# Rescheduling of the PEER top-k, row-fetch and gate-multiply steps around the expert score groups, and of the closing fetch and normalise steps

A Trainium2 kernel in Tile, reviewed for correctness before it was run.

## The reference

~~~python
import math
import jax, jax.numpy as jnp
from jax import lax
import numpy as np
D_MODEL = 1024
BATCH = 1
SEQ = 256
DEPTH = 1
D_SSM = D_MODEL // 2
SSM_GROUP = 16
SSM_GROUPS = D_SSM // SSM_GROUP
SSM_STATE = 64
SSM_DT_MIN = 0.001
SSM_DT_MAX = 0.1
N_HEADS = 8
HEAD_DIM = 64
D_ATT = N_HEADS * HEAD_DIM
ROT_DIM = HEAD_DIM // 4
ROPE_THETA = 500000.0
MOBA_BLOCK = 256
MOBA_TOPK = 3
Q_CHUNK = 128
D_IN = D_SSM + 3 * D_ATT + 2 * D_MODEL
PEER_HEADS = 8
PEER_KEYS = 128
PEER_EXPERTS = PEER_KEYS * PEER_KEYS
PEER_QDIM = 256
PEER_HALF = PEER_QDIM // 2
PEER_TOPK = 16
PEER_CHUNK = 128
D_PLE = 256
EPS = 1e-6
NEG = -1e30
kernel_name = "hybrid_s5_moba_peer_block"
def rmsnorm(x, g):
    x32 = x.astype(jnp.float32)
    y = x32 * lax.rsqrt(jnp.mean(x32 * x32, axis=-1, keepdims=True) + EPS)
    return (y * g.astype(jnp.float32)).astype(x.dtype)
def rotary_tables(positions):
    inv_freq = ROPE_THETA ** (-jnp.arange(0, ROT_DIM, 2, dtype=jnp.float32) / ROT_DIM)
    ang = positions.astype(jnp.float32)[..., None] * inv_freq
    return jnp.cos(ang)[:, None], jnp.sin(ang)[:, None]
def apply_partial_rope(t, cos, sin):
    half = ROT_DIM // 2
    t32 = t[..., :ROT_DIM].astype(jnp.float32)
    t1, t2 = t32[..., :half], t32[..., half:]
    rot = jnp.concatenate([t1 * cos - t2 * sin, t2 * cos + t1 * sin], axis=-1).astype(t.dtype)
    return jnp.concatenate([rot, t[..., ROT_DIM:]], axis=-1)
def s5_mixer(u, log_dt, a_re, a_im, b_re, b_im, c_re, c_im, d_skip, w_glu):
    f32 = jnp.float32
    Bsz, S, _ = u.shape
    u32 = u.astype(f32)
    ut = u32.reshape(Bsz, S, SSM_GROUPS, SSM_GROUP).transpose(1, 0, 2, 3)
    dt = jnp.exp(log_dt.astype(f32))[:, None]
    ar, ai = a_re.astype(f32), a_im.astype(f32)
    mag = jnp.exp(dt * ar)
    abar_re, abar_im = mag * jnp.cos(dt * ai), mag * jnp.sin(dt * ai)
    den = ar * ar + ai * ai
    nr, ni = abar_re - 1.0, abar_im
    f_re = (nr * ar + ni * ai) / den
    f_im = (ni * ar - nr * ai) / den
    br, bi = b_re.astype(f32), b_im.astype(f32)
    bb_re = f_re[..., None] * br - f_im[..., None] * bi
    bb_im = f_re[..., None] * bi + f_im[..., None] * br
    xin_re = jnp.einsum('sbgc,gnc->sbgn', ut, bb_re)
    xin_im = jnp.einsum('sbgc,gnc->sbgn', ut, bb_im)
    a_s_re = jnp.broadcast_to(abar_re[None, None], (S, 1, SSM_GROUPS, SSM_STATE))
    a_s_im = jnp.broadcast_to(abar_im[None, None], (S, 1, SSM_GROUPS, SSM_STATE))
    def combine(e1, e2):
        a1r, a1i, b1r, b1i = e1
        a2r, a2i, b2r, b2i = e2
        return (a2r * a1r - a2i * a1i,
                a2r * a1i + a2i * a1r,
                a2r * b1r - a2i * b1i + b2r,
                a2r * b1i + a2i * b1r + b2i)
    _, _, h_re, h_im = lax.associative_scan(combine, (a_s_re, a_s_im, xin_re, xin_im), axis=0)
    y = (jnp.einsum('sbgn,gcn->bsgc', h_re, c_re.astype(f32))
         - jnp.einsum('sbgn,gcn->bsgc', h_im, c_im.astype(f32)))
    y = y.reshape(Bsz, S, D_SSM) + d_skip.astype(f32) * u32
    y = jax.nn.gelu(y)
    y = y * jax.nn.sigmoid(y @ w_glu.astype(f32))
    return y.astype(u.dtype)
def moba_attention(q, k, v):
    f32 = jnp.float32
    Bsz, H, S, hd = q.shape
    nb = -(-S // MOBA_BLOCK)
    pad = nb * MOBA_BLOCK - S
    kp = jnp.pad(k, ((0, 0), (0, 0), (0, pad), (0, 0)))
    vp = jnp.pad(v, ((0, 0), (0, 0), (0, pad), (0, 0)))
    kb = kp.reshape(Bsz, H, nb, MOBA_BLOCK, hd)
    vb = vp.reshape(Bsz, H, nb, MOBA_BLOCK, hd)
    kmean = jnp.mean(kb.astype(f32), axis=3)
    qblk = jnp.arange(S) // MOBA_BLOCK
    gate = jnp.einsum('bhsd,bhnd->bhsn', q.astype(f32), kmean)
    past = jnp.arange(nb)[None, :] < qblk[:, None]
    gate = jnp.where(past, gate, NEG)
    k_sel = min(MOBA_TOPK, nb)
    _, sel = lax.top_k(gate, k_sel)
    sel_ok = sel < qblk[:, None]
    nc = S // Q_CHUNK
    scale = hd ** -0.5
    h_idx = jnp.arange(H)[:, None, None]
    def chunk(i):
        b = i // nc
        start = (i % nc) * Q_CHUNK
        qc = lax.dynamic_slice(q, (b, 0, start, 0), (1, H, Q_CHUNK, hd))[0]
        selc = lax.dynamic_slice(sel, (b, 0, start, 0), (1, H, Q_CHUNK, k_sel))[0]
        okc = lax.dynamic_slice(sel_ok, (b, 0, start, 0), (1, H, Q_CHUNK, k_sel))[0]
        kb_b = lax.dynamic_index_in_dim(kb, b, 0, keepdims=False)
        vb_b = lax.dynamic_index_in_dim(vb, b, 0, keepdims=False)
        kg = kb_b[h_idx, selc]
        vg = vb_b[h_idx, selc]
        own = (start // MOBA_BLOCK) * MOBA_BLOCK
        k_own = lax.dynamic_slice(kp, (b, 0, own, 0), (1, H, MOBA_BLOCK, hd))[0]
        v_own = lax.dynamic_slice(vp, (b, 0, own, 0), (1, H, MOBA_BLOCK, hd))[0]
        qpos = start + jnp.arange(Q_CHUNK)
        kpos = own + jnp.arange(MOBA_BLOCK)
        s_sel = jnp.einsum('hqd,hqjkd->hqjk', qc, kg).astype(f32) * scale
        s_sel = jnp.where(okc[..., None], s_sel, NEG).reshape(H, Q_CHUNK, k_sel * MOBA_BLOCK)
        s_own = jnp.einsum('hqd,hkd->hqk', qc, k_own).astype(f32) * scale
        s_own = jnp.where(kpos[None, :] <= qpos[:, None], s_own, NEG)
        probs = jax.nn.softmax(jnp.concatenate([s_sel, s_own], axis=-1), axis=-1).astype(v.dtype)
        p_sel = probs[..., :k_sel * MOBA_BLOCK].reshape(H, Q_CHUNK, k_sel, MOBA_BLOCK)
        p_own = probs[..., k_sel * MOBA_BLOCK:]
        return (jnp.einsum('hqjk,hqjkd->hqd', p_sel, vg)
                + jnp.einsum('hqk,hkd->hqd', p_own, v_own))
    out = lax.map(chunk, jnp.arange(Bsz * nc))
    return out.reshape(Bsz, nc, H, Q_CHUNK, hd).transpose(0, 2, 1, 3, 4).reshape(Bsz, H, S, hd)
def peer_ffn(h, w_q, keys1, keys2, u_tab, v_tab):
    f32 = jnp.float32
    Bsz, S, D = h.shape
    q = (h @ w_q).astype(f32).reshape(Bsz, S, PEER_HEADS, 2, PEER_HALF)
    s1 = jnp.einsum('bshd,hnd->bshn', q[..., 0, :], keys1.astype(f32))
    s2 = jnp.einsum('bshd,hnd->bshn', q[..., 1, :], keys2.astype(f32))
    v1, i1 = lax.top_k(s1, PEER_TOPK)
    v2, i2 = lax.top_k(s2, PEER_TOPK)
    cand = (v1[..., :, None] + v2[..., None, :]).reshape(Bsz, S, PEER_HEADS, PEER_TOPK * PEER_TOPK)
    top, flat = lax.top_k(cand, PEER_TOPK)
    e1 = jnp.take_along_axis(i1, flat // PEER_TOPK, axis=-1)
    e2 = jnp.take_along_axis(i2, flat % PEER_TOPK, axis=-1)
    experts = e1 * PEER_KEYS + e2
    gates = jax.nn.softmax(top, axis=-1).astype(h.dtype)
    T = Bsz * S
    nct = T // PEER_CHUNK
    hf = h.reshape(nct, PEER_CHUNK, D)
    ef = experts.reshape(nct, PEER_CHUNK, PEER_HEADS, PEER_TOPK)
    gf = gates.reshape(nct, PEER_CHUNK, PEER_HEADS, PEER_TOPK)
    def chunk(args):
        hc, ec, gc = args
        act = jax.nn.gelu(jnp.einsum('td,thkd->thk', hc, u_tab[ec]))
        return jnp.einsum('thk,thkd->td', gc * act, v_tab[ec])
    return lax.map(chunk, (hf, ef, gf)).reshape(Bsz, S, D)
def setup_inputs(seed: int = 0) -> dict:
    key = jax.random.key(seed)
    ks = jax.random.split(key, 32)
    nrm = lambda k, shape, s: jax.random.normal(k, shape, jnp.float32) * s
    L = DEPTH
    n_idx = jnp.arange(SSM_STATE, dtype=jnp.float32)
    return {
        "x": nrm(ks[0], (BATCH, SEQ, D_MODEL), 1.0),
        "p": nrm(ks[1], (DEPTH, BATCH, SEQ, D_PLE), 1.0),
        "positions": jnp.broadcast_to(jnp.arange(SEQ, dtype=jnp.int32), (BATCH, SEQ)),
        "g_mix": 1.0 + nrm(ks[2], (L, D_MODEL), 0.01),
        "w_in": nrm(ks[3], (L, D_MODEL, D_IN), D_MODEL ** -0.5),
        "ssm_log_dt": jax.random.uniform(ks[4], (L, SSM_GROUPS), jnp.float32,
                                         math.log(SSM_DT_MIN), math.log(SSM_DT_MAX)),
        "ssm_a_re": -0.5 + nrm(ks[5], (L, SSM_GROUPS, SSM_STATE), 0.01),
        "ssm_a_im": math.pi * n_idx + nrm(ks[6], (L, SSM_GROUPS, SSM_STATE), 0.01),
        "ssm_b_re": nrm(ks[7], (L, SSM_GROUPS, SSM_STATE, SSM_GROUP), (2 * SSM_GROUP) ** -0.5),
        "ssm_b_im": nrm(ks[8], (L, SSM_GROUPS, SSM_STATE, SSM_GROUP), (2 * SSM_GROUP) ** -0.5),
        "ssm_c_re": nrm(ks[9], (L, SSM_GROUPS, SSM_GROUP, SSM_STATE), SSM_STATE ** -0.5),
        "ssm_c_im": nrm(ks[10], (L, SSM_GROUPS, SSM_GROUP, SSM_STATE), SSM_STATE ** -0.5),
        "ssm_d": nrm(ks[11], (L, D_SSM), 1.0),
        "ssm_w_glu": nrm(ks[12], (L, D_SSM, D_SSM), D_SSM ** -0.5),
        "w_proj_ssm": nrm(ks[13], (L, D_SSM, D_MODEL), D_SSM ** -0.5),
        "w_proj_att": nrm(ks[14], (L, D_ATT, D_MODEL), D_ATT ** -0.5),
        "w_out": nrm(ks[15], (L, D_MODEL, D_MODEL), D_MODEL ** -0.5),
        "g_ffn": 1.0 + nrm(ks[16], (L, D_MODEL), 0.01),
        "peer_w_q": nrm(ks[17], (L, D_MODEL, PEER_HEADS * PEER_QDIM), D_MODEL ** -0.5),
        "peer_keys1": nrm(ks[18], (L, PEER_HEADS, PEER_KEYS, PEER_HALF), PEER_HALF ** -0.5),
        "peer_keys2": nrm(ks[19], (L, PEER_HEADS, PEER_KEYS, PEER_HALF), PEER_HALF ** -0.5),
        "peer_u": nrm(ks[20], (L, PEER_EXPERTS, D_MODEL), D_MODEL ** -0.5),
        "peer_v": nrm(ks[21], (L, PEER_EXPERTS, D_MODEL), PEER_HEADS ** -0.5),
        "g_ple": 1.0 + nrm(ks[22], (L, D_MODEL), 0.01),
        "ple_w_gate": nrm(ks[23], (L, D_MODEL, D_MODEL), D_MODEL ** -0.5),
        "ple_w_proj": nrm(ks[24], (L, D_PLE, D_MODEL), D_PLE ** -0.5),
        "g_final": 1.0 + nrm(ks[25], (D_MODEL,), 0.01),
    }
def reference(x, p, positions, g_mix, w_in, ssm_log_dt, ssm_a_re, ssm_a_im, ssm_b_re, ssm_b_im,
              ssm_c_re, ssm_c_im, ssm_d, ssm_w_glu, w_proj_ssm, w_proj_att, w_out, g_ffn,
              peer_w_q, peer_keys1, peer_keys2, peer_u, peer_v, g_ple, ple_w_gate, ple_w_proj,
              g_final):
    Bsz, S, _ = x.shape
    cos, sin = rotary_tables(positions)
    splits = [D_SSM, D_SSM + D_ATT, D_SSM + 2 * D_ATT, D_SSM + 3 * D_ATT, D_SSM + 3 * D_ATT + D_MODEL]
    def heads(t):
        return t.reshape(Bsz, S, N_HEADS, HEAD_DIM).transpose(0, 2, 1, 3)
    for i in range(DEPTH):
        h = rmsnorm(x, g_mix[i])
        z = h @ w_in[i]
        u_ssm, q, k, v, z_ga, z_gb = jnp.split(z, splits, axis=-1)
        y_a = s5_mixer(u_ssm, ssm_log_dt[i], ssm_a_re[i], ssm_a_im[i], ssm_b_re[i], ssm_b_im[i],
                       ssm_c_re[i], ssm_c_im[i], ssm_d[i], ssm_w_glu[i]) @ w_proj_ssm[i]
        qh = apply_partial_rope(heads(q), cos, sin)
        kh = apply_partial_rope(heads(k), cos, sin)
        att = moba_attention(qh, kh, heads(v))
        y_b = att.transpose(0, 2, 1, 3).reshape(Bsz, S, D_ATT) @ w_proj_att[i]
        merged = jax.nn.sigmoid(z_ga) * y_a + jax.nn.sigmoid(z_gb) * y_b
        x = x + merged @ w_out[i]
        x = x + peer_ffn(rmsnorm(x, g_ffn[i]), peer_w_q[i], peer_keys1[i], peer_keys2[i],
                         peer_u[i], peer_v[i])
        e = p[i] @ ple_w_proj[i]
        x = x + jax.nn.sigmoid(rmsnorm(x, g_ple[i]) @ ple_w_gate[i]) * e
    return rmsnorm(x, g_final)
_drawn_inputs = setup_inputs
def setup_inputs(seed=0):
    import zlib
    import numpy as np
    out = dict(_drawn_inputs(seed))
    spreads = {}
    factors = {'g_mix': 6.325,
     'ssm_a_re': 64.0,
     'ssm_b_re': 3.071,
     'ssm_b_im': 2.937,
     'ssm_c_re': 2.905,
     'ssm_c_im': 2.888,
     'g_ffn': 21.697,
     'g_ple': 64.0,
     'g_final': 31.542}
    for name, (base, spread) in spreads.items():
        noise = np.random.default_rng([zlib.crc32(name.encode()), seed]).standard_normal(out[name].shape)
        drawn = base * np.exp(spread * noise) if base else spread * noise
        out[name] = __import__('jax').numpy.asarray(drawn.astype(out[name].dtype))
    for name, factor in factors.items():
        out[name] = (out[name] * factor).astype(out[name].dtype)
    return out
~~~

## The kernel before

This version passed the check below.

Parts that the change does not touch are left out, as marked.

~~~python
from contextlib import ExitStack
import numpy as np
import concourse.bass as bass
import concourse.tile as tile
from concourse import mybir
from concourse.masks import make_identity
from concourse._compat import with_exitstack
F32 = mybir.dt.float32
F32R = mybir.dt.float32r
F16 = mybir.dt.float16
BF16 = mybir.dt.bfloat16
I32 = mybir.dt.int32
U32 = mybir.dt.uint32
AF = mybir.ActivationFunctionType
ALU = mybir.AluOpType
AX = mybir.AxisListType
PSUM = bass.MemoryType.PSUM
P = 128
T = 256
NT = T // P
D = 1024
DC = D // P
EPS = 1e-6
NEG = -1e30
HD = 64
NH = 8
ROT = 16
NG = 16
NE = 128
TOPK = 16
NCAND = 50
PW = 1024
W0 = 64
W1 = 96
ZEV = 'dve'
TAB_ACT = True
LEAD = 6
WBUFS = 9
RMS_AT = 6
BW_AT = 4.5
TAB_AT = [-3, 6.5, 13.0, 23.5]
X_AT = [8.0, 11.5, 13.51, 15.51, 20.01, 22.01, 23.51, 25.51]
Y_AT = [12.5, 15.5, 20.0, 22.0, 23.5, 25.5, 28.5, 30.5]
TURN_AT = [12.5, 15.5]
A_AT = [17, 20, 22.5, 25]
A_TURN = 3.5
A_OUT = 6.0
G_AT = [26.0, 30.5]
TAIL = 'gpppgp'
NB = 8
TI = 4
NG_ = NB // TI
GSCALE = 2.0 ** 14
SEG = 4
QKV = 'CAA'
V_LEAD = 2
RING = 18
GRP = NE // 4
DOTS_BY = 40
ROWS_FROM = 46
LATE = 32
NP = [P, P - LATE]
CHOSEN_BY = 23
Q_BY = 70
LATE_EVERY = 4
TOPK_BY = 21
ROWS_BY = [0, 0, 1, 3, 10, 17, 24, 31] + [31 + (n + 1) * (NE - DOTS_BY - 31) // (GRP - 8) for n in range(GRP - 8)]
X_BY = [6, 14, 22, 30]
E_BY = [80, 90]
LISTS0 = {g: (4 * (g - 8) // 3, 4 * (g - 7) // 3) for g in range(8, 20)}
CHOOSE0 = {17: 0, 20: 1}
CAND_ROWS = [(0, 1, 16), (1, 1, 8), (2, 1, 5), (3, 1, 4), (4, 1, 3), (5, 3, 2), (8, 8, 1)]
SM = {}
_o = 0
for _n, _w in (("g_mix", 8), ("g_ffn", 8), ("g_ple", 8), ("g_final", 8), ("ssm_d", 4), ("a_re", 16),
               ("a_im", 16), ("log_dt", 16), ("b_re", 256), ("b_im", 256), ("c_re", 256), ("c_im", 256)):
    SM[_n] = (_o, _w)
    _o += _w
SMW = _o
@with_exitstack
def block_kernel(ctx, tc, xT_d, xn_d, small_d, pos_d, pT_d, w_in_d, glu_d, pssm_d, patt_d, wout_d, wq_d,
                 keys_d, u_d, urow_d, v_d, gate_d, pproj_d, gfin_d, out_d):
    nc = tc.nc
    const = ctx.enter_context(tc.tile_pool(name="const", bufs=1))
    act = ctx.enter_context(tc.tile_pool(name="act", bufs=1))
    st_s = ExitStack()
    stream = st_s.enter_context(tc.tile_pool(name="stream", bufs=3, reuse_waits="tile"))
    ident = const.tile([P, P], F32, name="ident")
    make_identity(nc, ident)
    rst2 = const.tile([P, NT], F32, name="rst2")
    ones = const.tile([P, P], F32, name="ones")
    nc.gpsimd.memset(ones, 1.0)
    mhalf = const.tile([P, NT], F32, name="mhalf")
    nc.gpsimd.memset(mhalf, -0.5)
    gains = const.tile([P, 36], F32, name="gains")
    nc.scalar.dma_start(gains, small_d[:, :36])
    posi = const.tile([P, NT], I32, name="posi")
    nc.gpsimd.dma_start(posi, pos_d)
    ssm_w = []
    def sm(n):
        o, w = SM[n]
        return gains[:, o:o + w] if o < 36 else ssm_w[0][:, o - 36:o - 36 + w]
    def fetch(src_d):
        nat = stream.tile([P, PW], F32, name="nat", tag="w", bufs=WBUFS)
# ... lines 105 to 110 left out
    class Norm:
        def __init__(self, psp, tmp, src, tag, cb=3, eng=None):
            self.psp, self.tmp, self.src, self.tag, self.cb = psp, tmp, src, tag, cb
            self.eng = eng or nc.gpsimd
            if src is not None:
                self.ss = psp.tile([P, 512], F32, name="ss_" + tag, tag="C", bufs=cb)
        def add(self, sq, first, last):
            for t in range(NT):
                nc.tensor.matmul(self.ss[:, t:t + 1], sq[:, t * P:(t + 1) * P], ones[:, 0:1],
                                 start=first and t == 0, stop=last and t == NT - 1)
        def chunk(self, c):
            sq = self.tmp.tile([P, T], F32, name="sq" if c else "sqa")
            nc.scalar.activation(sq, self.src[:, c, :], AF.Square)
            if c == 0:
                self.acc = sq
            elif c < DC - 1:
                self.eng.tensor_tensor(self.acc, self.acc, sq, ALU.add)
            else:
                self.add(self.acc, True, False)
                self.add(sq, False, True)
        def rstd(self, r, rb=None):
            tmp = self.tmp
            with tc.high_priority():
                v = tmp.tile([P, NT], F32, name="rv")
                nc.vector.tensor_scalar(v, self.ss[:, :NT], 1.0 / D, EPS, ALU.mult, ALU.add)
                rs = tmp.tile([P, NT], F32, name="rs")
# ... lines 137 to 142 left out
                pb = self.psp.tile([P, 512], F32, name="rb_" + self.tag, tag="C", bufs=self.cb)
                for t in range(NT):
                    dg = tmp.tile([P, P], F32, name="dg")
# ... lines 146 to 148 left out
    def gain(src, gname, dst):
        g = sm(gname)
        for c in range(DC):
            if c % 2:
                nc.vector.tensor_scalar(dst[:, c, :], src[:, c, :], g[:, c:c + 1], None, ALU.mult)
            else:
                nc.scalar.activation(dst[:, c, :], src[:, c, :], AF.Copy, scale=g[:, c:c + 1])
    def sincos(pool, shape, ang, tag):
        MAGIC = 12582912.0
# ... lines 158 to 161 left out
        k = pool.tile(shape, F32, name="k_" + tag)
        nc.vector.tensor_scalar(k, ang, 1.0 / (2 * np.pi), MAGIC, ALU.mult, ALU.add)
        nc.vector.tensor_scalar(k, k, MAGIC, None, ALU.subtract)
        r = pool.tile(shape, F32, name="r_" + tag)
# ... lines 166 to 168 left out
        PI = float(np.nextafter(np.float32(np.pi), np.float32(0)))
        nc.vector.tensor_scalar(r, r, PI, -PI, ALU.min, ALU.max)
        s = pool.tile(shape, F32, name="s_" + tag)
        nc.scalar.activation(s, r, AF.Sin)
        c = pool.tile(shape, F32, name="c_" + tag)
# ... lines 174 to 177 left out
    with ExitStack() as p1:
        ph1 = p1.enter_context(tc.tile_pool(name="ph1", bufs=1))
        tmp = p1.enter_context(tc.tile_pool(name="tmp", bufs=2))
        psp = p1.enter_context(tc.tile_pool(name="ps1", bufs=3, space=PSUM))
        def bank(tag, name):
            return psp.tile([P, 512], F32, name=name, tag=tag, bufs=2 if tag == "A" else 3)
        hT = act.tile([P, DC, T], F32, name="hT", tag="h")
        first = stream.tile([P, PW], F32, name="nat", tag="w", bufs=WBUFS)
        nc.sync.dma_start(first[:, :512], w_in_d[0][:, :512])
        xT = act.tile([P, DC, T], F32, name="xT", tag="x")
        for c in range(0, DC, 2):
            nc.sync.dma_start(xT[:, c:c + 2, :], xT_d[:, c:c + 2, :])
            if c == 2:
# ... lines 191 to 206 left out
        u_s = ph1.tile([P, 4, T], F32, name="u_s")
        ups = [bank("AABB"[k], "up") for k in range(4)]
        rstd = ph1.tile([P, NT], F32, name="rstd")
        rbc = ph1.tile([P, T], F32, name="rbc")
        nm = Norm(psp, tmp, None, "mix")
        nm.ss = ph1.tile([P, NT], F32, name="ssx")
        ssq = ph1.tile([P, NT, SEG], F32, name="ssq")
        xn = ph1.tile([P, NT, D], F32, name="xn", tag="g0")
# ... lines 215 to 217 left out
        xs = ph1.tile([P, w], F32, name="xs", tag="g1")
# ... lines 219 to 223 left out
        s1 = p1.enter_context(tc.tile_pool(name="ssm_s", bufs=1))
        ssm_w.append(s1.tile([P, SMW - 36], F32, name="ssm_w"))
        nc.gpsimd.dma_start(ssm_w[0][:, :48], small_d[:, 36:84])
        nc.sync.dma_start(ssm_w[0][:, 48:], small_d[:, 84:])
        def st(name):
            return s1.tile([P, NG], F32, name=name)
# ... lines 230 to 252 left out
        bblk = ph1.tile([P, 2, NG, 2, 16], F32, name="bblk", tag="ys")
        cblk = s1.tile([P, 2, NG, 2, 16], F32, name="cblk")
# ... lines 255 to 260 left out
        mm = ph1.tile([P, 4, NG, 16], F32, name="mm", tag="yl")
# ... lines 262 to 274 left out
        bw = s1.tile([P, 2, 4, P], F32, name="bw")
# ... lines 276 to 282 left out
        MAGIC = 12582912.0
# ... lines 284 to 289 left out
        tii = s1.tile([P, T], I32, name="tii")
        nc.gpsimd.iota(tii, pattern=[[1, T]], base=0, channel_multiplier=0)
        tio = s1.tile([P, T], F32, name="tio")
        nc.vector.tensor_copy(tio, tii)
        hpi = s1.tile([P, 1], F32, name="hpi")
        nc.gpsimd.memset(hpi, float(np.pi / 2))
        ec = s1.tile([P, NG, T], F32, name="ec")
        es = s1.tile([P, NG, T], F32, name="es")
        def tables(k):
            km = s1.tile([P, 4, T], F32, name="km")
            an = s1.tile([P, 4, T], F32, name="an")
# ... lines 301 to 321 left out
        rp = p1.enter_context(tc.tile_pool(name="rope", bufs=1))
        posf = rp.tile([P, NT], F32, name="posf")
        nc.vector.tensor_copy(posf, posi)
        ang = rp.tile([P, NT, 8], F32, name="ang")
# ... lines 326 to 328 left out
        ssp = p1.enter_context(tc.tile_pool(name="ssm_p", bufs=2))
        gat = [ph1.tile([P, DC, T], F32, name=f"gat{i}", tag=f"g{i}") for i in range(2)]
        y_s = ph1.tile([P, 4, T], F32, name="y_s", tag="ys")
        pairs = {}
        def ssm_in(n):
            k, pr = n // 2, n % 2
            g0 = 2 * n
            wc = ssp.tile([P, 2, 2, T], F32, name="wc")
            ws = ssp.tile([P, 2, 2, T], F32, name="ws")
# ... lines 338 to 350 left out
            gt = ssp.tile([P, 2, 2, T], F32, name="gt", bufs=1)
# ... lines 352 to 378 left out
        qk = [ph1.tile([P, NT, 512], F32, name=f"qk{i}", tag=f"n{i}") for i in range(2)]
        v_sb = ph1.tile([P, NT, 512], F32, name="v_sb", tag="b4")
        qkT = ph1.tile([P, 2, 4, T], F32, name="qkT", tag="b8")
        nats = {}
        def nat_piece(w, i, pc):
# ... lines 384 to 401 left out
            r1, r2, r3, r4 = (rp.tile([P, NT, NH, 8], F32, name=f"rt{i}") for i in range(4))
# ... lines 403 to 418 left out
        atp = p1.enter_context(tc.tile_pool(name="att_p", bufs=2))
        cmask = s1.tile([P, P], BF16, name="cmask")
        ident16 = s1.tile([P, P], BF16, name="ident16")
# ... lines 422 to 425 left out
        ath = ph1.tile([P, 4, T], F32, name="at", tag="n0")
        heads = {}
        def att_scores(m):
            sc = atp.tile([P, 2, 3, P], F32, name="scs")
            mx = atp.tile([P, NT, 2], F32, name="mx")
            sm_ = atp.tile([P, NT, 2], F32, name="sum")
# ... lines 432 to 449 left out
        def att_turn(m):
            sc = heads[m]
            heads[m] = []
            for r in range(2):
# ... lines 454 to 456 left out
                pts = atp.tile([P, 3 * P], F32, name="pts")
# ... lines 458 to 483 left out
        sgl = ph1.tile([P, 4, T], F32, name="sgl", tag="b8")
# ... lines 485 to 547 left out
        hn = act.tile([P, DC, T], F32, name="hn", tag="h")
        gf = sm("g_ffn")
        for c in range(DC):
            pc = take()
            ps = bank("A", "wop")
            mm_T(ps, pc, 8, P, 0, gat[0])
            nc.vector.scalar_tensor_tensor(xT[:, c, :], ps[:, :T], 0.5, xT[:, c, :], ALU.mult, ALU.add)
            if c % 2 == 0:
                nc.vector.tensor_scalar(hn[:, c, :], xT[:, c, :], gf[:, c:c + 1], None, ALU.mult)
            else:
                nc.scalar.activation(hn[:, c, :], xT[:, c, :], AF.Copy, scale=gf[:, c:c + 1])
            nm.chunk(c)
        nm.rstd(rst2)
    st_s.close()
    EW = NE - W0
    iot4 = const.tile([P, P, TI], F16, name="iot4")
    e1T = const.tile([P, T], F16, name="e1T")
    e2T = const.tile([P, T], F16, name="e2T")
    gTh = const.tile([P, P], F16, name="gTh")
    gTl = const.tile([P, P], F16, name="gTl")
    pg_s = ExitStack()
    psG = pg_s.enter_context(tc.tile_pool(name="psG", bufs=2, space=PSUM, reuse_waits="tile"))
    dense = ctx.enter_context(tc.tile_pool(name="dense", bufs=1, side="right", reuse_waits="tile"))
    gate1 = dense.tile([P, P], F32, name="gate1")
    rowU = dense.tile([P, P], I32, name="rowU")
    rowV = dense.tile([P, P], I32, name="rowV")
    dots = dense.tile([P, P], F32, name="dots")
    sa_s = ExitStack()
    hx = sa_s.enter_context(tc.tile_pool(name="hx", bufs=1, side="right", reuse_waits="tile"))
    h1n = hx.tile([P, D], F32, name="h1n")
    sA = sa_s.enter_context(tc.tile_pool(name="sA", bufs=1, side="right", reuse_waits="tile"))
    SA = sA.tile([P, W0, P], F32, name="SA")
    sB = ctx.enter_context(tc.tile_pool(name="sB", bufs=1, reuse_waits="tile"))
    SB = sB.tile([P, W1 - W0, P], F32, name="SB")
    ps_s = ExitStack()
    psX = ps_s.enter_context(tc.tile_pool(name="psX", bufs=2, space=PSUM, reuse_waits="tile"))
    psS = ps_s.enter_context(tc.tile_pool(name="psS", bufs=2, space=PSUM, reuse_waits="tile"))
    S_ = [SA, SB, None]
    S_AT = [0, W0, W1, NE]
# ... lines 587 to 591 left out
    def fetch_dense(src_d):
        nat = dense.tile([P, PW], F32, name="dn", tag="ring", bufs=RING)
        nc.sync.dma_start(nat, src_d)
        return nat
    def fetch_rows(src_d, rows):
        sel = dense.tile([P, D], F32, name="sel", tag="ring", bufs=RING)
        nc.gpsimd.indirect_dma_start(out=sel, out_offset=None, in_=src_d,
                                     in_offset=bass.IndirectOffsetOnAxis(ap=rows, axis=0))
        return sel
    pe = [None]
    def in_turn():
        return tc.issue_after(pe[0].ins) if pe[0] is not None else ExitStack()
    def turn_h():
        for h in range(2):
            ps = psX.tile([P, 512], F32, name="h1p", tag="X")
            with in_turn():
                for i in range(4):
                    pe[0] = nc.tensor.transpose(ps[:, i * P:(i + 1) * P], hn[:, 4 * h + i, P:], ident)
            nc.scalar.activation(h1n[:, h * 512:(h + 1) * 512], ps, AF.Copy, scale=rst2[:, 1:2])
    turned_s = []
    def s_turn():
        g, sn = turned_s.pop(0)
        pt = psS.tile([P, 512], F32, name="pt", tag="T")
        with in_turn():
            for q in range(4):
                pe[0] = nc.tensor.transpose(pt[:, q * P:(q + 1) * P], sn[:, q * P:(q + 1) * P], ident)
        nc.scalar.activation(s_slots(4 * g, 4), pt.rearrange("p (q t) -> p q t", q=4), AF.Copy)
    def s_group(g):
        ps = psS.tile([P, 512], F32, name="sp", tag="S")
        for i in range(4):
            w = fetch_dense(u_d[4 * g + i]).rearrange("p (k n) -> p k n", k=2)
            with in_turn():
                for k in range(2):
                    c = 2 * i + k
                    pe[0] = nc.tensor.matmul(ps, hn[:, c, :P], w[:, k, :], start=(c == 0), stop=(c == DC - 1))
        sn = hx.tile([P, 512], F32, name="sn", bufs=2)
        nc.scalar.activation(sn, ps, AF.Gelu_apprx_tanh, scale=rst2[:, 0:1])
        if turned_s:
            s_turn()
# ... lines 631 to 634 left out
    with tc.tile_pool(name="topk", bufs=1, reuse_waits="tile") as tk:
        keys = tk.tile([P, 16, P], F32, name="keys")
        nc.scalar.dma_start(keys, keys_d)
        ioi = tk.tile([P, P], I32, name="ioi")
        nc.gpsimd.iota(ioi, pattern=[[1, P]], base=0, channel_multiplier=0)
        nc.vector.tensor_copy(iot4, ioi.unsqueeze(2).to_broadcast([P, P, TI]))
        HH = NH // 2
        cst = tk.tile([P, 3, TOPK, HH], F16, name="cst")
        o = last = row = 0
        for i0, ni_, nj in CAND_ROWS:
            for a in range(ni_):
                for n, x in enumerate((o, last, row)):
                    nc.gpsimd.memset(cst[:, n, row], float(x))
                o, last, row = o + nj, nj, row + 1
        v1s = [tk.tile([P, 16, TOPK], F32, name=f"v1{t}") for t in range(NT)]
        ixs = [tk.tile([P, 16, TOPK], U32, name=f"ix{t}") for t in range(NT)]
        ens = [tk.tile([P, 2, P], F32, name=f"en{t}") for t in range(NT)]
        gate0 = tk.tile([P, P], F32, name="gate0")
        gates = [gate0, gate1]
        sc0 = tk.tile([P, 16, P], F32, name="sc0")
        def best(t, i, sc):
            v1, ix = v1s[t], ixs[t]
            s2 = tk.tile([P, P], F32, name="s2", bufs=2)
            nc.vector.max(v1[:, i, 0:8], sc)
            nc.vector.match_replace(s2, v1[:, i, 0:8], sc, -3.0e38)
            nc.vector.max(v1[:, i, 8:16], s2)
            nc.vector.max_index(ix[:, i, 0:8], v1[:, i, 0:8], sc)
            nc.vector.max_index(ix[:, i, 8:16], v1[:, i, 8:16], s2)
        def lists(i):
            w = fetch_dense(wq_d[i]).rearrange("p (k n) -> p k n", k=DC)
            ps = psS.tile([P, 512], F32, name="q2p", tag="S")
            with in_turn():
                for k in range(DC):
                    pe[0] = nc.tensor.matmul(ps[:, :T], w[:, k], hn[:, k], start=(k == 0), stop=(k == DC - 1))
            q2 = tk.tile([P, T], F32, name="q2", bufs=2)
            nc.scalar.activation(q2, ps[:, :T], AF.Copy)
            px = psX.tile([P, 512], F32, name="scp", tag="X")
            for t in (1, 0):
                nc.tensor.matmul(px[:, t * P:(t + 1) * P], q2[:, t * P:(t + 1) * P], keys[:, i, :], start=True, stop=True)
            sc1 = tk.tile([P, P], F32, name="sc1", bufs=3)
            nc.scalar.activation(sc1, px[:, P:T], AF.Copy, scale=rst2[:, 1:2])
            nc.scalar.activation(sc0[:, i, :], px[:, :P], AF.Copy, scale=rst2[:, 0:1])
            best(1, i, sc1)
        def fold(x):
            n = TOPK // 2
            while n:
                nc.vector.tensor_tensor(x[..., :n, :, :], x[..., :n, :, :], x[..., n:2 * n, :, :], ALU.add)
                n //= 2
        def choose(t, half):
            ls = slice(8 * half, 8 * half + 8)
            js = slice(64 * half, 64 * half + 64)
            v1, ix = v1s[t][:, ls], ixs[t][:, ls]
            ixf = tk.tile([P, 2, TOPK, HH], F32, name="ixf")
            nc.vector.tensor_copy(ixf, ix.rearrange("p (h s) k -> p s k h", s=2))
            dx = tk.tile([P, 2, TOPK, HH], F16, name="dx")
# ... lines 690 to 692 left out
            cv = tk.tile([P, HH, NCAND], F32, name="cv")
            o = 0
            for i0, ni_, nj in CAND_ROWS:
                n = ni_ * nj
                if nj == 1:
                    nc.vector.tensor_tensor(cv[:, :, o:o + n], vv[:, :, 0, i0:i0 + ni_],
                                            vv[:, :, 1, 0:1].to_broadcast([P, HH, ni_]), ALU.add)
                else:
                    for a in range(ni_):
                        nc.vector.tensor_tensor(cv[:, :, o + a * nj:o + (a + 1) * nj], vv[:, :, 1, 0:nj],
                                                vv[:, :, 0, i0 + a:i0 + a + 1].to_broadcast([P, HH, nj]), ALU.add)
                o += n
            tv = tk.tile([P, HH, TOPK], F32, name="tv")
            tp = tk.tile([P, HH, TOPK], U32, name="tp")
            for h in range(HH):
                c2 = tk.tile([P, NCAND], F32, name="c2", bufs=2)
# ... lines 709 to 713 left out
            tpf = tk.tile([P, TOPK, HH], F16, name="tpf")
# ... lines 715 to 719 left out
            ge = tk.tile([P, TOPK, TOPK, HH], F16, name="ge")
            dd = tk.tile([P, 2, TOPK, TOPK, HH], F16, name="dd")
            colh = tk.tile([P, TOPK, HH], F16, name="colh")
# ... lines 723 to 729 left out
            n = TOPK // 2
            while n:
                nc.vector.tensor_tensor(dd[:, :, :n].rearrange("p e m k h -> p e (m k h)"),
                                        dd[:, :, :n].rearrange("p e m k h -> p e (m k h)"),
# ... lines 734 to 736 left out
            if t:
                nc.vector.scalar_tensor_tensor(rowU[:, js], e12[:, 0], float(NE), e12[:, 1], ALU.mult, ALU.add)
            nc.vector.tensor_copy(ens[t][:, :, js], e12)
            gx = gates[t][:, js].rearrange("p (k h) -> p k h", h=HH)
# ... lines 741 to 743 left out
            gs = tk.tile([P, HH], F32, name="gs")
# ... lines 745 to 747 left out
        def turn_choices(t):
            ts = slice(t * P, (t + 1) * P)
            ps = psX.tile([P, 512], F32, name="tkT", tag="X")
            for e in range(2):
                nc.tensor.transpose(ps[:, e * P:(e + 1) * P], ens[t][:, e, :], ident)
            if t == 0:
                nc.tensor.transpose(ps[:, 2 * P:3 * P], gate0, ident)
            nc.vector.tensor_copy(e1T[:, ts], ps[:, 0:P])
            nc.vector.tensor_copy(e2T[:, ts], ps[:, P:2 * P])
            if t == 0:
                gsc = tk.tile([P, P], F32, name="gsc")
                nc.vector.tensor_scalar(gsc, ps[:, 2 * P:3 * P], GSCALE, None, ALU.mult)
                nc.vector.tensor_copy(gTh, gsc)
                nc.vector.tensor_tensor(gTl, gsc, gTh, ALU.subtract)
            else:
                nc.vector.scalar_tensor_tensor(rowV, e2T[:, ts], float(P), e1T[:, ts], ALU.mult, ALU.add)
        nsel = 0
        def rows_until(g):
            nonlocal nsel
            while nsel < ROWS_BY[g]:
                dot_rows(nsel)
                nsel += 1
        def first_choices(g):
            if g in LISTS0:
                for i in range(*LISTS0[g]):
                    best(0, i, sc0[:, i, :])
            if g in CHOOSE0:
                choose(0, CHOOSE0[g])
        for i in range(8):
            lists(i)
        turn_h()
        choose(1, 0)
        for g in range(TOPK_BY):
            if 4 <= g < 8:
                lists(2 * g)
                s_group(g)
                lists(2 * g + 1)
            else:
                s_group(g)
            rows_until(g)
            if g == 7:
                choose(1, 1)
            first_choices(g)
        turn_choices(0)
        turn_choices(1)
    sC = ctx.enter_context(tc.tile_pool(name="sC", bufs=1, reuse_waits="tile"))
    S_[2] = sC.tile([P, NE - W1, P], F32, name="SC")
    C3 = sC.tile([P, 4 * 1024], F32, name="C3")
    nc.gpsimd.memset(C3, 0.0)
    oh_s = ExitStack()
    ohp = oh_s.enter_context(tc.tile_pool(name="ohp", bufs=2))
    def g_select(b, half):
        w = W0 if half == 0 else EW
        e0 = 0 if half == 0 else W0
        ts = slice(b * NB, (b + 1) * NB)
        def tok(x):
            return x[:, ts].rearrange("p (g b) -> p g b", b=TI)
        def over(x, n):
            return tok(x).unsqueeze(2).to_broadcast([P, NG_, n, TI])
        def idx(n0, n):
            return iot4[:, n0:n0 + n, :].unsqueeze(1).to_broadcast([P, NG_, n, TI])
        o1 = ohp.tile([P, NG_, P, TI], F16, name="o1")
        nc.vector.tensor_tensor(o1, idx(0, P), over(e1T, P), ALU.is_equal)
        oq = ohp.tile([P, NG_, w, TI], F16, name="oq")
        nc.vector.tensor_tensor(oq, idx(e0, w), over(e2T, w), ALU.is_equal)
        oh = ohp.tile([P, NG_, w, TI], F16, name="ohh")
        ol = ohp.tile([P, NG_, w, TI], F16, name="ohl")
# ... lines 815 to 817 left out
    def g_apply(b, half, sel):
        w = W0 if half == 0 else EW
        ts = slice(b * NB, (b + 1) * NB)
        o1, oh, ol = sel
        ps = psG.tile([P, 512], F32, name="gps")
        pv = ps[:, :NB * w].rearrange("p (t e) -> p t e", t=NB)
        with in_turn():
            for i in range(NB):
                gi, ti = i // TI, i % TI
                nc.tensor.matmul(pv[:, i, :], o1[:, gi, :, ti], ol[:, gi, :, ti], start=True, stop=False)
                pe[0] = nc.tensor.matmul(pv[:, i, :], o1[:, gi, :, ti], oh[:, gi, :, ti], start=False, stop=True)
        for i in ((0,), (1, 2))[half]:
            sv = S_[i][:, :, ts]
            o = S_AT[i] - half * W0
            nc.vector.scalar_tensor_tensor(sv, pv[:, :, o:o + S_AT[i + 1] - S_AT[i]].rearrange("p t e -> p e t"),
# ... lines 833 to 837 left out
    def g_step(n):
        if n + 1 < len(jobs):
            sel[n + 1] = g_select(*jobs[n + 1])
        g_apply(*jobs[n], sel.pop(n))
    done = 0
    for g in range(TOPK_BY, GRP):
        s_group(g)
        rows_until(g)
        want = min(nb, (g + 1 - TOPK_BY) * nb // (GRP - 1 - TOPK_BY))
        while done < want:
            g_step(done)
            done += 1
    s_turn()
    ps_s.close()
    def columns():
        nc.scalar.activation(dots, dots, AF.Gelu_apprx_tanh)
        nc.vector.tensor_tensor(dots, dots, gate1, ALU.mult)
        cps = psG.tile([P, 512], F32, name="cps", tag="gps")
        with in_turn():
            pe[0] = nc.tensor.transpose(cps[:, :P], dots, ident)
        nc.vector.tensor_copy(C3.rearrange("p (q x) -> p q x", q=4)[:, :, 0:1024:33],
                              cps[:, :P].rearrange("p (q s) -> p q s", q=4))
    def settle(t):
        for d in range(2):
            dsl = slice(d * 512, (d + 1) * 512)
            np_ = NP[t]
            nc.vector.tensor_tensor(x_n[:np_, t, dsl], x_n[:np_, t, dsl], acc[t][d][:np_], ALU.add)
    with tc.tile_pool(name="psV1", bufs=1, space=PSUM, side="right", reuse_waits="tile") as psV1:
        v0_s = ExitStack()
        psV0 = v0_s.enter_context(tc.tile_pool(name="psV0", bufs=1, space=PSUM, side="right", reuse_waits="tile"))
        acc = [[p.tile([P, 512], F32, name=f"va{t}{d}") for d in range(2)] for t, p in enumerate((psV0, psV1))]
        v_rows = v_d.rearrange("e p d -> (e p) d")
        chosen = 0
        def v_tile(e2):
            nat = fetch_dense(v_d[e2])
            with in_turn():
                for d in range(2):
                    pe[0] = nc.tensor.matmul(acc[0][d], s_slot(e2), nat[:, d * 512:(d + 1) * 512],
                                             start=(e2 == 0), stop=(e2 == NE - 1))
        def v_chosen(s):
            rows = [fetch_rows(v_rows, rowV[:, 32 * q + s:32 * q + s + 1]) for q in range(3)]
            with in_turn():
                for d in range(2):
                    for q in range(3):
                        t = 32 * q + s
                        pe[0] = nc.tensor.matmul(acc[1][d][32 * q:32 * q + 32, :], C3[:, 32 * t:32 * t + 32],
                                                 rows[q][:, d * 512:(d + 1) * 512], start=(s == 0), stop=(s == 31),
                                                 tile_position=(0, 32 * q))
        acc_l = psV1.tile([P, 512], F32, name="val")[:, :256]
        def v_late(s):
            t = P - LATE + s
            rows = fetch_rows(v_rows, rowV[:, t:t + 1])
            with in_turn():
                for q in range(4):
                    pe[0] = nc.tensor.matmul(acc_l[32 * q:32 * q + 32, :], C3[:, 32 * t:32 * t + 32],
                                             rows[:, q * 256:(q + 1) * 256], start=(s == 0), stop=(s == LATE - 1),
                                             tile_position=(0, 32 * q))
        x_n = act.tile([P, NT, D], F32, name="x_n", tag="h")
        def x_part(t, h):
            ps = psG.tile([P, 512], F32, name="xnp", tag="gps")
            with in_turn():
                for i in range(4):
                    pe[0] = nc.tensor.transpose(ps[:, i * P:(i + 1) * P], xT[:, 4 * h + i, t * P:(t + 1) * P], ident)
            nc.scalar.activation(x_n[:, t, h * 512:(h + 1) * 512], ps, AF.Copy)
        def e_part(i):
            w = fetch_dense(pproj_d[i]).rearrange("p (k n) -> p k n", k=2)
            for t in range(NT):
                ps = psG.tile([P, 512], F32, name="ep", tag="gps")
# ... lines 906 to 909 left out
            ps = psG.tile([P, 512], F32, name="ep", tag="gps")
# ... lines 911 to 918 left out
        def x_quarters():
            ps = psG.tile([P, 512], F32, name="xqp", tag="gps")
# ... lines 921 to 926 left out
        for e2 in range(NE):
# ... lines 928 to 947 left out
            if e2 == W0:
                sa_s.close()
                oh_s.close()
                eE = ctx.enter_context(tc.tile_pool(name="eE", bufs=1, reuse_waits="tile"))
                e_n = eE.tile([P, NT, D], F32, name="e_n")
                pT = eE.tile([P, 2, T], F32, name="pT")
                nc.sync.dma_start(pT, pT_d)
                e_q = eE.tile([P, 256], F32, name="e_q")
                x_q = eE.tile([P, 256], F32, name="x_q")
                g_q = eE.tile([P, 256], F32, name="g_q")
                for q in range(4):
                    nc.sync.dma_start(g_q[32 * q:32 * q + 32], gfin_d[:, q * 256:(q + 1) * 256].to_broadcast([32, 256]))
                same = eE.tile([P, 4, 32], F32, name="same")
                nc.vector.tensor_reduce(same[:, 0, :], ident.rearrange("p (q i) -> p i q", i=32), AX.X, ALU.add)
                nc.vector.tensor_copy(same[:, 1:, :], same[:, 0:1, :].to_broadcast([P, 3, 32]))
                g_row = eE.tile([P, D], F32, name="g_row")
                nc.sync.dma_start(g_row, gfin_d.to_broadcast([P, D]))
                gE = ctx.enter_context(tc.tile_pool(name="gE", bufs=1, side="right", reuse_waits="tile"))
            if e2 >= W0 and (e2 - W0) % 7 == 3 and len(gate) < 8:
                c = len(gate)
                gate.append(gE.tile([P, PW], F32, name=f"g{c}"))
                nc.sync.dma_start(gate[c], gate_d[c])
        assert len(gate) == 8
        settle(0)
        v0_s.close()
        pg_s.close()
        psE = ctx.enter_context(tc.tile_pool(name="psE", bufs=2, space=PSUM, reuse_waits="tile"))
        hf = act.tile([P, DC, T], F32, name="hf", tag="x")
        sq_s = eE.tile([P, 2 * NT, 2], F32, name="sq_s")
        sq_q = eE.tile([P, 2], F32, name="sq_q")
        def squares(t, h, i):
            junk = eE.tile([P, 512], F32, name="junk")
# ... lines 980 to 982 left out
        def rms(i, r, half):
            np_ = NP[i % NT] if i < 2 * NT else P
            with tc.high_priority():
                v = eE.tile([P, 1], F32, name=f"v{i}")[:np_]
                rs = eE.tile([P, 1], F32, name=f"rs{i}")[:np_]
# ... lines 988 to 991 left out
                else:
                    ps = psE.tile([P, 512], F32, name="sqp", tag="X")
                    k = i - 2 * NT
                    with in_turn():
                        pe[0] = nc.tensor.matmul(ps[:, 0:1], same.rearrange("p q i -> p (q i)"), sq_q[:, k:k + 1],
                                                 start=True, stop=True)
                    nc.vector.tensor_scalar(v, ps[:, 0:1], 1.0 / D, EPS, ALU.mult, ALU.add)
# ... lines 999 to 1004 left out
        r_all = eE.tile([P, 2 * NT + 2], F32, name="r_all")
        gp = sm("g_ple")
        def turn_x(t, h):
            np_ = NP[t]
            ts = slice(t * P, t * P + np_)
            ps = psE.tile([P, 512], F32, name="x2T", tag="X")
            with in_turn():
                for i in range(4):
                    c = 4 * h + i
                    pe[0] = nc.tensor.transpose(ps[:, i * P:i * P + np_], x_n[:np_, t, c * P:(c + 1) * P],
                                                ident[:np_, :np_])
            for i in range(4):
                c = 4 * h + i
                pc = ps[:, i * P:i * P + np_]
                if i % 2:
                    nc.vector.tensor_scalar(hf[:, c, ts], pc, gp[:, c:c + 1], None, ALU.mult)
                else:
                    nc.scalar.activation(hf[:, c, ts], pc, AF.Copy, scale=gp[:, c:c + 1])
        def norm_x(t):
            for h in range(2):
# ... lines 1025 to 1028 left out
        def gated(t, h):
            np_ = NP[t]
            ts = slice(t * P, t * P + np_)
            hs = slice(h * 512, (h + 1) * 512)
            ps = psE.tile([P, 512], F32, name="gp", tag="A", bufs=2)[:np_]
            with in_turn():
                for c in range(DC):
                    pe[0] = nc.tensor.matmul(ps, hf[:, c, ts], gate_w(c, h), start=(c == 0), stop=(c == DC - 1))
            sg = eE.tile([P, 512], F32, name="sg", bufs=2)[:np_]
            x = x_n[:np_, t, hs]
            nc.scalar.activation(sg, ps, AF.Tanh, scale=r_all[:np_, t:t + 1])
            nc.vector.scalar_tensor_tensor(sg, sg, 1.0, e_n[:np_, t, hs], ALU.add, ALU.mult)
            nc.vector.scalar_tensor_tensor(x, sg, 0.5, x, ALU.mult, ALU.add)
            squares(t, h, NT + t)
            nc.vector.tensor_tensor(x, x, g_row[:np_, hs], ALU.mult)
        def finish(t):
# ... lines 1045 to 1047 left out
            for h in range(2):
                hs = slice(h * 512, (h + 1) * 512)
                o = x_n[:np_, t, hs]
                if h:
                    nc.scalar.activation(o, o, AF.Copy, scale=r2[:np_])
                else:
                    nc.vector.tensor_scalar(o, o, r2[:np_], None, ALU.mult)
                (nc.scalar if h else nc.sync).dma_start(out_d[:np_, t, hs], o)
        def late():
            nc.vector.tensor_tensor(x_q, x_q, acc_l, ALU.add)
            jq = eE.tile([P, 256], F32, name="jq")
            ps = psE.tile([P, 512], F32, name="xqT", tag="X")
            with in_turn():
                for j in range(2):
                    pe[0] = nc.tensor.transpose(ps[:, j * P:(j + 1) * P], x_q[:, j * P:(j + 1) * P], ident)
            nc.scalar.activation(jq, x_q, AF.Square, accum_out=sq_q[:, 0:1])
            hq = eE.tile([P, DC, LATE], F32, name="hq")
            nc.vector.tensor_tensor(hq.rearrange("p (q j) i -> p q j i", j=2),
                                    ps[:, :256].rearrange("p (j q i) -> p q j i", j=2, q=4),
                                    gp.rearrange("p (q j) -> p q j", j=2).unsqueeze(3).to_broadcast([P, 4, 2, LATE]),
                                    ALU.mult)
            r1, r2 = (r_all[:, 2 * NT + i:2 * NT + i + 1] for i in range(2))
            rms(2 * NT, r1, True)
            pg = psE.tile([P, 512], F32, name="gpq", tag="A", bufs=2)[:, :256]
            with in_turn():
                for c in range(DC):
                    for q in range(4):
                        pe[0] = nc.tensor.matmul(pg[32 * q:32 * q + 32, :], hq[:, c, :],
                                                 gate_w(c, q // 2)[:, q % 2 * 256:q % 2 * 256 + 256],
                                                 start=(c == 0), stop=(c == DC - 1), tile_position=(0, 32 * q))
            sg = eE.tile([P, 256], F32, name="sgq")
            nc.scalar.activation(sg, pg, AF.Tanh, scale=r1)
            nc.vector.scalar_tensor_tensor(sg, sg, 1.0, e_q, ALU.add, ALU.mult)
            nc.vector.scalar_tensor_tensor(x_q, sg, 0.5, x_q, ALU.mult, ALU.add)
# ... lines 1082 to 1085 left out
            for q in range(4):
                (nc.scalar if q % 2 else nc.sync).dma_start(out_d[P - LATE:, 1, q * 256:(q + 1) * 256],
                                                            x_q[32 * q:32 * q + 32, :])
        def steps(t):
            return [lambda: turn_x(t, 0), lambda: (turn_x(t, 1), norm_x(t)), lambda: gated(t, 0), lambda: gated(t, 1),
                    lambda: finish(t)]
        todo = steps(0)
        while chosen < 32:
            v_chosen(chosen)
            chosen += 1
            if todo:
                todo.pop(0)()
        settle(1)
        todo += steps(1)
        for i in range(LATE):
            v_late(i)
            if todo and i % LATE_EVERY == LATE_EVERY - 1:
                todo.pop(0)()
        assert not todo
        late()
def layout(inputs):
    f = {k: np.asarray(v) for k, v in inputs.items()}
    def pieces(w, kc, nn):
        n = w.shape[1]
        return w.reshape(kc, P, n // nn, nn).transpose(2, 1, 0, 3).reshape(n // nn, P, kc * nn)
# ... lines 1111 to 1126 left out
    out = {
        "xT": f["x"][0].reshape(T, DC, P).transpose(2, 1, 0),
        "xn": f["x"][0].reshape(NT, P, D).transpose(1, 0, 2),
        "small": np.concatenate(sml, 1),
# ... lines 1131 to 1138 left out
        "keys": k12.transpose(3, 0, 1, 2).reshape(P, 16, P),
        "u": f["peer_u"][0].reshape(P, GRP, 4, 4, 2, P).transpose(1, 3, 5, 4, 2, 0).reshape(NE, P, PW),
        "urow": f["peer_u"][0],
        "v": f["peer_v"][0].reshape(P, NE, D).transpose(1, 0, 2),
        "gate": np.concatenate([chunked(f["ple_w_gate"][0][:, :512]), chunked(f["ple_w_gate"][0][:, 512:])]),
        "pproj": pieces(f["ple_w_proj"][0], 2, 512),
# ... lines 1145 to 1147 left out
def kernel(**inputs):
# ... lines 1149 to 1152 left out
    for name, a in layout(inputs).items():
        arrays[f"in_{name}"] = a
        args.append(nc.dram_tensor(f"in_{name}", a.shape, mybir.dt.from_np(a.dtype), kind="ExternalInput").ap())
    args.append(nc.dram_tensor("out_0", (P, NT, D), F32, kind="ExternalOutput").ap())
# ... lines 1157 to 1162 left out
~~~

## The change

The change makes the second token block's expert choices available sooner. The query and key-score work for the first eight lists is split by token block, with the query weights kept in the ring between the two passes, so `choose(1, 0)` can start after half the matmul work. The first block's lists and choices move earlier, the top-k pool closes after 15 score groups instead of 21, and the gate multiply spreads over more groups. In the tail, the closing steps run at chosen fetch counts from `STEPS_AT` instead of at a fixed interval.

~~~diff
--- before.py
+++ after.py
@@ -59,17 +59,17 @@
 DOTS_BY = 40
 ROWS_FROM = 46
 LATE = 32
 NP = [P, P - LATE]
-CHOSEN_BY = 23
+CHOSEN_BY = 19
 Q_BY = 70
-LATE_EVERY = 4
-TOPK_BY = 21
-ROWS_BY = [0, 0, 1, 3, 10, 17, 24, 31] + [31 + (n + 1) * (NE - DOTS_BY - 31) // (GRP - 8) for n in range(GRP - 8)]
+STEPS_AT = [[1, 2, 5, 9, 11], [1, 3, 9, 18, 20]]
+TOPK_BY = 15
+ROWS_BY = [1, 3, 5, 7, 12, 17, 22, 27] + [27 + (n + 1) * (NE - DOTS_BY - 27) // (GRP - 8) for n in range(GRP - 8)]
 X_BY = [6, 14, 22, 30]
 E_BY = [80, 90]
-LISTS0 = {g: (4 * (g - 8) // 3, 4 * (g - 7) // 3) for g in range(8, 20)}
-CHOOSE0 = {17: 0, 20: 1}
+LISTS0 = {g: (2 * g - 2, 2 * g) for g in range(5, 9)}
+CHOOSE0 = {1: 0, 10: 1}
 CAND_ROWS = [(0, 1, 16), (1, 1, 8), (2, 1, 5), (3, 1, 4), (4, 1, 3), (5, 3, 2), (8, 8, 1)]
 SM = {}
 _o = 0
 for _n, _w in (("g_mix", 8), ("g_ffn", 8), ("g_ple", 8), ("g_final", 8), ("ssm_d", 4), ("a_re", 16),
@@ -659,23 +659,31 @@
             nc.vector.match_replace(s2, v1[:, i, 0:8], sc, -3.0e38)
             nc.vector.max(v1[:, i, 8:16], s2)
             nc.vector.max_index(ix[:, i, 0:8], v1[:, i, 0:8], sc)
             nc.vector.max_index(ix[:, i, 8:16], v1[:, i, 8:16], s2)
-        def lists(i):
-            w = fetch_dense(wq_d[i]).rearrange("p (k n) -> p k n", k=DC)
+        kept = {}
+        def lists(i, blocks):
+            if i not in kept:
+                kept[i] = fetch_dense(wq_d[i]).rearrange("p (k n) -> p k n", k=DC)
+            w = kept[i]
+            ts = slice(blocks[0] * P, (blocks[-1] + 1) * P)
             ps = psS.tile([P, 512], F32, name="q2p", tag="S")
             with in_turn():
                 for k in range(DC):
-                    pe[0] = nc.tensor.matmul(ps[:, :T], w[:, k], hn[:, k], start=(k == 0), stop=(k == DC - 1))
+                    pe[0] = nc.tensor.matmul(ps[:, ts], w[:, k], hn[:, k, ts], start=(k == 0), stop=(k == DC - 1))
             q2 = tk.tile([P, T], F32, name="q2", bufs=2)
-            nc.scalar.activation(q2, ps[:, :T], AF.Copy)
+            nc.scalar.activation(q2[:, ts], ps[:, ts], AF.Copy)
             px = psX.tile([P, 512], F32, name="scp", tag="X")
-            for t in (1, 0):
+            for t in reversed(blocks):
                 nc.tensor.matmul(px[:, t * P:(t + 1) * P], q2[:, t * P:(t + 1) * P], keys[:, i, :], start=True, stop=True)
-            sc1 = tk.tile([P, P], F32, name="sc1", bufs=3)
-            nc.scalar.activation(sc1, px[:, P:T], AF.Copy, scale=rst2[:, 1:2])
-            nc.scalar.activation(sc0[:, i, :], px[:, :P], AF.Copy, scale=rst2[:, 0:1])
-            best(1, i, sc1)
+            if 1 in blocks:
+                sc1 = tk.tile([P, P], F32, name="sc1", bufs=3)
+                nc.scalar.activation(sc1, px[:, P:T], AF.Copy, scale=rst2[:, 1:2])
+            if 0 in blocks:
+                nc.scalar.activation(sc0[:, i, :], px[:, :P], AF.Copy, scale=rst2[:, 0:1])
+                del kept[i]
+            if 1 in blocks:
+                best(1, i, sc1)
         def fold(x):
             n = TOPK // 2
             while n:
                 nc.vector.tensor_tensor(x[..., :n, :, :], x[..., :n, :, :], x[..., n:2 * n, :, :], ALU.add)
@@ -773,16 +781,19 @@
                     best(0, i, sc0[:, i, :])
             if g in CHOOSE0:
                 choose(0, CHOOSE0[g])
         for i in range(8):
-            lists(i)
+            lists(i, (1,))
         turn_h()
         choose(1, 0)
+        for i in range(8):
+            lists(i, (0,))
+            best(0, i, sc0[:, i, :])
         for g in range(TOPK_BY):
             if 4 <= g < 8:
-                lists(2 * g)
+                lists(2 * g, (0, 1))
                 s_group(g)
-                lists(2 * g + 1)
+                lists(2 * g + 1, (0, 1))
             else:
                 s_group(g)
             rows_until(g)
             if g == 7:
@@ -1088,21 +1099,17 @@
                                                             x_q[32 * q:32 * q + 32, :])
         def steps(t):
             return [lambda: turn_x(t, 0), lambda: (turn_x(t, 1), norm_x(t)), lambda: gated(t, 0), lambda: gated(t, 1),
                     lambda: finish(t)]
-        todo = steps(0)
-        while chosen < 32:
-            v_chosen(chosen)
-            chosen += 1
-            if todo:
-                todo.pop(0)()
-        settle(1)
-        todo += steps(1)
-        for i in range(LATE):
-            v_late(i)
-            if todo and i % LATE_EVERY == LATE_EVERY - 1:
-                todo.pop(0)()
-        assert not todo
+        for n, (fetches, at) in enumerate((((P - LATE) // 3 - chosen, STEPS_AT[0]), (LATE, STEPS_AT[1]))):
+            todo = list(zip(at, steps(n)))
+            if n:
+                settle(1)
+            for i in range(fetches):
+                v_late(i) if n else v_chosen(chosen + i)
+                if todo and i + 1 == todo[0][0]:
+                    todo.pop(0)[1]()
+            assert not todo
         late()
 def layout(inputs):
     f = {k: np.asarray(v) for k, v in inputs.items()}
     def pieces(w, kc, nn):
~~~

## The check

The check is the build for the chip, then a run in the instruction-level simulator with its race detector on. The run must end, and the outputs must be finite and agree with the reference within bounds. The ways it can end:

A. it passes
B. a data race: two accesses to the same memory (SBUF, PSUM or DRAM) that nothing orders, a PSUM bank conflict among them
C. a semaphore race: a wait that different increments can meet, or an increment or clear that is not ordered with a wait and can change what the wait sees
D. deadlock or hang: instructions wait on each other for ever, whether the build finds the cycle, the simulator stops, or the run times out
E. NaN or inf turns up in an output or on the way
F. wrong values: finite, but they differ from the reference by more than the check allows
G. a read of memory that was never written or still holds another tile's data, or an access out of bounds
H. the build refuses the kernel: no space, an operand or instruction that the hardware rules do not allow, or a check of the builder such as low-precision accumulation
I. the chip stops the program with an error

## The review, before the run

**Split `lists`.** The `(1,)` pass writes `ps[:, P:T]`, `q2[:, P:T]` and `px[:, P:T]` and reads only those columns. The `(0,)` pass does the same with `:P`. No unwritten half of `q2` or `px` is read. Each score product is a single matmul with `start=True, stop=True`. The Trainium skill's "PSUM — Partial Sum Buffer" says a first matmul clears written-bits and not data, so the two column halves of `px` do not disturb each other. Safe.

**Ring.** `kept` holds 8 weight tiles of `RING = 18`. In code order no other ring tile is fetched before the second pass frees them in the same order, and `in_turn()` fixes the PE order of the matmuls that read them. Program order always makes progress, so no slot cycle appears.

**First-block lists.** `best(0, i)` runs for 0..7 in the new loop. `LISTS0` gives g=5: 8,9; g=6: 10,11; g=7: 12,13; g=8: 14,15. `sc0[:, i]` for those is written at g=4..7, always one group earlier. `choose(0,0)` at g=1 and `choose(0,1)` at g=10 follow their lists. Safe.

**Row fetches.** `choose(1,0)` fills `rowU[:, 0:64]` before g=0. By g=7 only 27 rows are fetched, and `choose(1,1)` fills the rest there. `ROWS_BY` has 32 entries and ends at 27+61 = 88, as before. Safe.

**Tail.** With `chosen` at 19, 32−19 = 13 fetches remain, and `STEPS_AT[0]` ends at 11. The second list ends at 20 of 32. `settle(1)` still follows the last `v_chosen`. Safe if the hidden loop leaves `chosen` equal to `CHOSEN_BY`.

**Gate multiply against the score slots: least trust.** `g_apply(b, 0, ...)` takes `sv = S_[0][:, :, ts]`, which is all 64 slots of `SA` for eight tokens, and multiplies them in place. So every slot 0..63 must already hold its GELU value. Group g fills slots 4g..4g+3 through `s_slots(4 * g, 4)`, so slots 60..63 belong to group 15.

The fill is one group late. `s_group(g)` computes `sn`, then runs `if turned_s: s_turn()`, which pops the previous group. The single `s_turn()` after the whole loop confirms that one group stays pending. Group 15 therefore reaches `SA` only inside `s_group(16)`.

The step count is `want = min(nb, (g + 1 - TOPK_BY) * nb // (GRP - 1 - TOPK_BY))`. The line defining `nb` is not shown. With 128 tokens and `NB = 8` it should be 16, covering half 0. Half 1 cannot be included, because it needs slots up to 127, which are complete only after the last `s_turn()`.

- Before, `TOPK_BY = 21`: the first step came at g=21, with slots through 83 written.
- Now, `TOPK_BY = 15`: at g=15, `want = 1 * 16 // 16 = 1`. `s_group(15)` has turned only group 14, so slots 0..59 are written. `g_step(0)` then reads `SA[:, 60:64, 0:8]`, which no instruction has written.

Dependency tracking cannot repair this, because the producer comes later in the code. Tile sees a read followed by a write and keeps that order. `s_turn()` for group 15 then overwrites the product with ungated GELU values, so eight tokens would also lose their gates for four `e2` columns.

Before that matters, the simulator meets the read itself. `SA` is opened after the first phase's pools close, so these bytes are either fresh NaN or an earlier tile's leftovers. Both make it an invalid read. At g=16 the later steps would be fine. Only job 0 is early, and `TOPK_BY = 16` would have been sufficient.

**Space and PSUM.** Pool sizes and the eight PSUM banks do not change. `sC` and `ohp` still open after the top-k pool closes.

Chances: A 7, B 2, C 1, D 3, E 7, F 6, G 71, H 2, I 1.

Forecast: G.

## The result

The version read memory that it had not written, or went out of bounds.

~~~text
RuntimeError: Attempt to read data for sbuf tensor SA_1500 (id: 202) accessed memory that's potentially conflicting with
  - tii_206 (line 290, id: 48)
  - tio_208 (line 292, id: 49)
  - hpi_210 (line 294, id: 50)
~~~

## The repair

A later version passed the same check. Against the failing version:

~~~diff
--- before.py
+++ after.py
@@ -58,18 +58,19 @@
 GRP = NE // 4
 DOTS_BY = 40
 ROWS_FROM = 46
 LATE = 32
 NP = [P, P - LATE]
 CHOSEN_BY = 19
 Q_BY = 70
 STEPS_AT = [[1, 2, 5, 9, 11], [1, 3, 9, 18, 20]]
 TOPK_BY = 15
+G_FROM = 15
 ROWS_BY = [1, 3, 5, 7, 12, 17, 22, 27] + [27 + (n + 1) * (NE - DOTS_BY - 27) // (GRP - 8) for n in range(GRP - 8)]
 X_BY = [6, 14, 22, 30]
 E_BY = [80, 90]
 LISTS0 = {g: (2 * g - 2, 2 * g) for g in range(5, 9)}
 CHOOSE0 = {1: 0, 10: 1}
 CAND_ROWS = [(0, 1, 16), (1, 1, 8), (2, 1, 5), (3, 1, 4), (4, 1, 3), (5, 3, 2), (8, 8, 1)]
 SM = {}
 _o = 0
 for _n, _w in (("g_mix", 8), ("g_ffn", 8), ("g_ple", 8), ("g_final", 8), ("ssm_d", 4), ("a_re", 16),
@@ -778,19 +779,20 @@
         def first_choices(g):
             if g in LISTS0:
                 for i in range(*LISTS0[g]):
                     best(0, i, sc0[:, i, :])
             if g in CHOOSE0:
                 choose(0, CHOOSE0[g])
         for i in range(8):
             lists(i, (1,))
         turn_h()
-        choose(1, 0)
+        with tc.high_priority():
+            choose(1, 0)
         for i in range(8):
             lists(i, (0,))
             best(0, i, sc0[:, i, :])
         for g in range(TOPK_BY):
             if 4 <= g < 8:
                 lists(2 * g, (0, 1))
                 s_group(g)
                 lists(2 * g + 1, (0, 1))
             else:
@@ -848,19 +850,19 @@
     sel = {0: g_select(*jobs[0])}
     def g_step(n):
         if n + 1 < len(jobs):
             sel[n + 1] = g_select(*jobs[n + 1])
         g_apply(*jobs[n], sel.pop(n))
     done = 0
     for g in range(TOPK_BY, GRP):
         s_group(g)
         rows_until(g)
-        want = min(nb, (g + 1 - TOPK_BY) * nb // (GRP - 1 - TOPK_BY))
+        want = min(nb, max(0, g - G_FROM) * nb // (GRP - 1 - G_FROM))
         while done < want:
             g_step(done)
             done += 1
     s_turn()
     ps_s.close()
     def columns():
         nc.scalar.activation(dots, dots, AF.Gelu_apprx_tanh)
         nc.vector.tensor_tensor(dots, dots, gate1, ALU.mult)
         cps = psG.tile([P, 512], F32, name="cps", tag="gps")
~~~

## Which parts matter

Each of these was run through the same check:

- only the part of the repair at lines 67 to 67 (from `ROWS_BY = [1, 3, 5, 7, 12, 17, 22, 27] + [27 + (n + 1) * (NE - DOTS_BY`) of the failing version: read memory that it had not written, or went out of bounds, as before
- only the part of the repair at lines 787 to 787 (from `choose(1, 0)`) of the failing version: read memory that it had not written, or went out of bounds, as before
- the repair without its part at lines 787 to 787 (from `choose(1, 0)`) of the failing version: passed the check
- the repair without its part at lines 857 to 857 (from `want = min(nb, (g + 1 - TOPK_BY) * nb // (GRP - 1 - TOPK_BY))`) of the failing version: read memory that it had not written, or went out of bounds, as before

## Why

**The fault.** The gate multiply now starts one score group too early. `g_apply` for half 0 takes `sv = S_[i][:, :, ts]` with `i = 0`. That is all 64 slots of `SA` for the eight tokens of block `b`. Every slot 0..63 must therefore be filled before the first such step.

The slots are filled one group late. `s_group(g)` computes `sn` and then runs `if turned_s: s_turn()`, which turns the previous group into `s_slots(4 * g, 4)`. The single `s_turn()` after the loop drains the last pending group. Slots 60..63 belong to group 15 and are written only inside `s_group(16)`.

The step count is `want = min(nb, (g + 1 - TOPK_BY) * nb // (GRP - 1 - TOPK_BY))`. The definition of `nb` is left out. 128 tokens in blocks of `NB = 8` make it 16.

- With `TOPK_BY = 21`, the first step came at g = 21: 1 * 16 // 10 = 1. By then `s_group(21)` had turned group 20, so slots 0..83 were written.
- With `TOPK_BY = 15`, the first step comes at g = 15: 1 * 16 // 16 = 1. `s_group(15)` has turned only group 14, so slots 0..59 are written.

`g_step(0)` at g = 15 therefore reads slots 60..63, tokens 0..7, of `SA` before any write. The automatic ordering cannot help, because the writer stands later in the code than the reader.

**The message.** The read of `SA_1500` meets bytes that still belong to `tii`, `tio` and `hpi`, three tiles made one after another in the first phase's `s1` pool. From the start of slot 60 to token 7 of slot 63 is 3 * 512 + 32 = 1568 bytes per partition. `tio` is 1024 bytes, so one span of that size can touch all three. No addresses are printed, so this is agreement and not proof.

**The repair.** `G_FROM = 15` and the new `want` belong together. `max(0, g - G_FROM) * nb // (GRP - 1 - G_FROM)` gives 0 at g = 15 and 1 at g = 16, after `s_group(16)` has turned group 15. It still reaches 16 at g = 31. The read now follows the write in code order, so this cures the fault and does not merely quiet the checker.

The runs decide this:

- The repair without `with tc.high_priority():` around `choose(1, 0)` passes, so the two `G_FROM` parts are enough.
- The repair without the new `want` line fails as before.
- The inserted constant alone fails as before, since nothing uses it.
- The priority change alone fails as before. It has nothing to do with the fault.

The new `want` line without the constant would name an undefined variable (not run). Setting `TOPK_BY = 16` would by the same arithmetic give the first step at g = 16 (not run).

The split `lists`, the kept ring tiles, `LISTS0`, `CHOOSE0`, `ROWS_BY`, `CHOSEN_BY` and `STEPS_AT` are unchanged in the passing version, so none of them needed repair.

**Not settled.** The message does not name the reading instruction, and the definitions of `nb`, `jobs` and `s_slots`, the append to `turned_s` and the remaining operands of the multiply that writes `sv` are left out. The passing and failing runs leave little room for another reader.

## On a chip

By the code it would do harm: the step would multiply leftover phase-one bytes, and the later `s_turn()` for group 15 would then overwrite slots 60..63 with values that were never gated for tokens 0..7, giving wrong outputs with no error. This rests on the code order only and was not run on a chip.

## The review in hindsight

The review was right in letter, place and cause. The step that decided it was to put the slot range that `g_apply` reads (0..63) beside the lag of `s_turn`, and then to evaluate `want` at the first trip for both values of `TOPK_BY`. "`s_group(15)` has turned only group 14, so slots 0..59 are written" is the whole fault.

It took `nb` as 16 from the token count and `NB`, and said that the line was not shown. It also foresaw that the bytes would be "either fresh NaN or an earlier tile's leftovers"; the message shows the latter. Its remark that "Only job 0 is early" follows from the arithmetic, since slots 0..63 are all written by g = 16; the repair moves every step one group later, so the runs do not test that remark.

The places that it closed as safe, among them the split `lists`, the row counts and the tail, stand unchanged in the version that passed.

## What to carry to other kernels

When a constant that starts a consumer loop is moved earlier, evaluate the consumer's count at its first trip and compare the range it reads with what the producer has written by then. Count the lag of a producer that holds one item back: a group computed in this trip may reach its buffer only in the next. Automatic ordering follows code order, so it cannot save a read placed before its write.
